# Deeper weight prefetch across blocks, a second buffer for the gate-projection product, and rescheduled statistics and normalisation of the next block's rows

A Trainium2 kernel in raw Bass, reviewed for correctness before it was run.

## The reference

~~~python
import jax, jax.numpy as jnp
from jax import lax
import numpy as np
D_MODEL = 1024
BATCH = 1
SEQ = 2048
DEPTH = 1
MIX_WIDTH = D_MODEL
WIDTH_A = MIX_WIDTH // 2
WIDTH_B = MIX_WIDTH - WIDTH_A
HEADS_A = 4
HEAD_DIM_A = WIDTH_A // HEADS_A
GROUPS_B = 4
CHUNK = 128
CONV_K = 3
PLE_DIM = 256
EPS = 1e-6
SPLITS = [WIDTH_A, WIDTH_A, WIDTH_A, WIDTH_B, WIDTH_B, WIDTH_B, WIDTH_B]
PROJ_WIDTH = sum(SPLITS)
kernel_name = "hybrid_sgu_shortconv_ple_trunk"
def rmsnorm(x, g):
    xf = x.astype(jnp.float32)
    y = xf * lax.rsqrt(jnp.mean(xf * xf, axis=-1, keepdims=True) + EPS)
    return (y * g.astype(jnp.float32)).astype(x.dtype)
def layernorm(x, g, b):
    xf = x.astype(jnp.float32)
    mu = jnp.mean(xf, axis=-1, keepdims=True)
    xc = xf - mu
    var = jnp.mean(xc * xc, axis=-1, keepdims=True)
    y = xc * lax.rsqrt(var + EPS)
    return (y * g.astype(jnp.float32) + b.astype(jnp.float32)).astype(x.dtype)
def spatial_gating(u, v, ln_g, ln_b, w_s, b_s):
    bsz, s_len, _ = v.shape
    n_chunks = s_len // CHUNK
    v = layernorm(v, ln_g, ln_b)
    vh = v.reshape(bsz, n_chunks, CHUNK, HEADS_A, HEAD_DIM_A)
    mask = jnp.tril(jnp.ones((CHUNK, CHUNK), dtype=w_s.dtype))
    ws = w_s * mask[None]
    mixed = jnp.einsum('hts,bnshd->bnthd', ws, vh)
    mixed = mixed + jnp.transpose(b_s)[None, None, :, :, None]
    return u * mixed.reshape(bsz, s_len, WIDTH_A)
def gated_short_conv(h, gate_b, gate_c, conv_w):
    s_len = h.shape[1]
    xc = gate_c * h
    xp = jnp.pad(xc, ((0, 0), (CONV_K - 1, 0), (0, 0)))
    y = xp[:, 0:s_len] * conv_w[:, 0]
    for k in range(1, CONV_K):
        y = y + xp[:, k:k + s_len] * conv_w[:, k]
    return gate_b * y
def setup_inputs(seed: int = 0) -> dict:
    key = jax.random.key(seed)
    ks = jax.random.split(key, 16)
    f32 = jnp.float32
    x = jax.random.normal(ks[0], (BATCH, SEQ, D_MODEL), f32)
    p = jax.random.normal(ks[1], (DEPTH, BATCH, SEQ, PLE_DIM), f32)
    norm_g = 1.0 + 0.02 * jax.random.normal(ks[2], (DEPTH, D_MODEL), f32)
    w_in = jax.random.normal(ks[3], (DEPTH, D_MODEL, PROJ_WIDTH), f32) * D_MODEL ** -0.5
    ln_v_g = 1.0 + 0.02 * jax.random.normal(ks[4], (DEPTH, WIDTH_A), f32)
    ln_v_b = 0.02 * jax.random.normal(ks[5], (DEPTH, WIDTH_A), f32)
    w_s = 0.5 * jax.random.normal(ks[6], (DEPTH, HEADS_A, CHUNK, CHUNK), f32) * CHUNK ** -0.5
    b_s = 1.0 + 0.1 * jax.random.normal(ks[7], (DEPTH, HEADS_A, CHUNK), f32)
    conv_w = jax.random.normal(ks[8], (DEPTH, WIDTH_B, CONV_K), f32) * CONV_K ** -0.5
    w_out = jax.random.normal(ks[9], (DEPTH, MIX_WIDTH, D_MODEL), f32) * MIX_WIDTH ** -0.5
    ple_norm_g = 1.0 + 0.02 * jax.random.normal(ks[10], (DEPTH, D_MODEL), f32)
    w_ple_gate = jax.random.normal(ks[11], (DEPTH, D_MODEL, D_MODEL), f32) * D_MODEL ** -0.5
    w_ple_proj = 0.5 * jax.random.normal(ks[12], (DEPTH, PLE_DIM, D_MODEL), f32) * PLE_DIM ** -0.5
    final_g = 1.0 + 0.02 * jax.random.normal(ks[13], (D_MODEL,), f32)
    return {"x": x, "p": p, "norm_g": norm_g, "w_in": w_in, "ln_v_g": ln_v_g,
            "ln_v_b": ln_v_b, "w_s": w_s, "b_s": b_s, "conv_w": conv_w,
            "w_out": w_out, "ple_norm_g": ple_norm_g, "w_ple_gate": w_ple_gate,
            "w_ple_proj": w_ple_proj, "final_g": final_g}
def reference(x, p, norm_g, w_in, ln_v_g, ln_v_b, w_s, b_s, conv_w, w_out,
              ple_norm_g, w_ple_gate, w_ple_proj, final_g):
    split_idx = list(np.cumsum(SPLITS)[:-1])
    for i in range(DEPTH):
        hn = rmsnorm(x, norm_g[i])
        proj = hn @ w_in[i]
        u_a, v_a, z_a, h_b, gb, gc, z_b = jnp.split(proj, split_idx, axis=-1)
        out_a = spatial_gating(u_a, v_a, ln_v_g[i], ln_v_b[i], w_s[i], b_s[i]) * jax.nn.silu(z_a)
        out_b = gated_short_conv(h_b, gb, gc, conv_w[i]) * jax.nn.silu(z_b)
        x = x + jnp.concatenate([out_a, out_b], axis=-1) @ w_out[i]
        gate = jax.nn.sigmoid(rmsnorm(x, ple_norm_g[i]) @ w_ple_gate[i])
        x = x + gate * (p[i] @ w_ple_proj[i])
    return rmsnorm(x, final_g)
_drawn_inputs = setup_inputs
def setup_inputs(seed=0):
    import zlib
    import numpy as np
    out = dict(_drawn_inputs(seed))
    spreads = {}
    factors = {'norm_g': 3.172,
     'ln_v_g': 64.0,
     'ln_v_b': 64.0,
     'ple_norm_g': 64.0,
     'final_g': 7.519,
     'p': 7.726,
     'b_s': 5.361,
     'w_ple_gate': 8.0,
     'w_ple_proj': 7.731}
    for name, (base, spread) in spreads.items():
        noise = np.random.default_rng([zlib.crc32(name.encode()), seed]).standard_normal(out[name].shape)
        drawn = base * np.exp(spread * noise) if base else spread * noise
        out[name] = __import__('jax').numpy.asarray(drawn.astype(out[name].dtype))
    for name, factor in factors.items():
        out[name] = (out[name] * factor).astype(out[name].dtype)
    return out
~~~

## The kernel before

This version passed the check below.

Parts that the change does not touch are left out, as marked.

~~~python
from contextlib import ExitStack
import concourse.bass as bass
from concourse import mybir
P = 128
HALF = 512
F32 = mybir.dt.float32
F32R = mybir.dt.float32r
I32 = mybir.dt.int32
BF16 = mybir.dt.bfloat16
ALU = mybir.AluOpType
ACT = mybir.ActivationFunctionType
EPS = 1e-6
RSQRT_MAGIC = 0x5F3759DF
NEWTON_ROUNDS = 3
V0, T0, O0, G0, UNITS = 0, 4, 28, 36, 46
Q = 4 * UNITS
PARTS = ("z_a", "u", "h", "gate_c", "gate_b", "z_b")
O_CHUNKS = ((4, 5), (6, 7), (0, 1), (2, 3))
def unit_kind(u):
    if u < T0:
        return "V", 0, u
    if u < O0:
# ... lines 23 to 27 left out
READERS = (["act"] * 4 + ["dve", "dve", "act", "dve", "dve", "dve"] * 4 + ["dve"] * 8 + ["act"] * 16)
ACC_BANKS = 6
ACT_READS = READERS.count("act")
DVE_READS = READERS.count("dve")
def acc_index(u, tile):
    kind, a, part = unit_kind(u)
    if kind == "V":
# ... lines 35 to 42 left out
JOBS_AFTER = {
# ... lines 44 to 55 left out
JOBS = sum(len(v) for v in JOBS_AFTER.values())
PRO_JOBS = 10
def jobs_of(last):
    return [(u, job) for u in sorted(JOBS_AFTER) for job in JOBS_AFTER[u] if not (last and job[0] == "xt")]
def build(nc, x, p, norm_g, w_in, ln_v_g, ln_v_b, w_s, b_s, conv_w, w_out, ple_norm_g, w_ple_gate,
# ... lines 61 to 65 left out
    KC = d // P
    TILES = HALF // P
    BLOCKS = seq // HALF
    KP = ple // P
# ... lines 70 to 80 left out
    with ExitStack() as ctx:
        def sb(name, shape, dt):
            return ctx.enter_context(nc.sbuf_tensor(name, shape, dt))
        def sem(name):
            return ctx.enter_context(nc.semaphore(name))
# ... lines 86 to 128 left out
        acc = ctx.enter_context(nc.psum_tensor("acc", [P, ACC_BANKS, HALF], F32))
        small = ctx.enter_context(nc.psum_tensor("small", [P, 2, HALF], F32))
# ... lines 131 to 158 left out
        xn_ready = sem("xn_ready")
        x2_ready = sem("x2_ready")
        y_ready = sem("y_ready")
        rstd_ready = sem("rstd_ready")
        vec_step = sem("vec_step")
        ident_ready = sem("ident_ready")
        masked = sem("masked")
        pool_set = sem("pool_set")
        VEC_PRO, VEC_BLOCK = 23, 92
        EVENTS_PRO, EVENTS = 2, 5
        block = ctx.enter_context(nc.Block())
        def w_source(u):
            kind, a, part = unit_kind(u % UNITS)
            if kind == "V":
                return w_in_k[:, 2 * part:2 * part + 2, COLUMN0["v"]:COLUMN0["v"] + HALF]
# ... lines 174 to 183 left out
        def w_view(t, u):
            k = KC if unit_kind(u % UNITS)[0] == "T" else 2
            return t[:, u % 2, :].rearrange("p (k n) -> p k n", k=k)
        def quarter(b, u, tile=3):
            return b * Q + 4 * u + tile + 1
        def event(b, e):
            return b * EVENTS + EVENTS_PRO + e + 1
        def over_blocks(eng, body):
# ... lines 192 to 194 left out
        @block.sync
        def _(sp):
            def load_w(b, u):
                if not (isinstance(b, int) and b == 0 and u < 2):
                    sp.wait_ge(w_lo_ready, b * UNITS + u - 1)
                sp.dma_start(w_view(w_raw, u), w_source(u)).then_inc(w_landed[u % 2], 16)
            sp.sem_inc(out_stored, 16 * TILES)
            for i in range(TILES):
                sp.dma_start(x_res[:, i, :], x_tiles[0, i]).then_inc(x_first_landed[i], 16)
                if i == 1:
                    load_w(0, 0)
                    sp.dma_start(norm_b[:, :], norm_g[0:1, :].to_broadcast([P, d])).then_inc(norm_landed, 16)
            load_w(0, 1)
            sp.dma_start(uz[:, 0, :].rearrange("t (h s) -> t h s", h=heads),
                         w_s[0].rearrange("h t s -> t h s")).then_inc(const_landed, 16)
            sp.dma_start(uz[:, 1, :], b_s.rearrange("l h t -> l (h t)").to_broadcast([P, heads * P])).then_inc(const_landed, 16)
            load_w(0, 2)
            with nc.allow_non_contiguous_dma(reason="a few hundred parameters, once"):
                sp.dma_start(ln_g_c[:, :], ln_v_g[0].rearrange("(h p) -> p h", p=P)).then_inc(const_landed, 16)
                sp.dma_start(ln_b_c[:, :], ln_v_b[0].rearrange("(h p) -> p h", p=P)).then_inc(const_landed, 16)
                sp.dma_start(conv_c[:, :, :], conv_w[0].rearrange("(h p) k -> p h k", p=P)).then_inc(const_landed, 16)
                sp.dma_start(ple_c[:, :], ple_norm_g[0].rearrange("(k p) -> p k", p=P)).then_inc(const_landed, 16)
            load_w(0, 3)
            sp.dma_start(final_b[:, :], final_g.rearrange("(l n) -> l n", l=1).to_broadcast([P, d])).then_inc(const_landed, 16)
            load_w(0, 4)
            def body(b, last):
                for u in range(5, UNITS if last else UNITS + 5):
                    load_w(b, u)
                    if u == 12:
                        sp.wait_ge(out_stored, (b + 1) * (16 * TILES))
                        sp.wait_ge(xt_done, b * 8 + 8)
                        sp.dma_start(x_res[:, :, :], x_block[b]).then_inc(x_res_landed, 16)
                        sp.dma_start(p_nat[:, :, :], p_block[b]).then_inc(p_landed, 16)
                    if u == 5 and not last:
                        for i in (0, 1):
                            sp.wait_ge(xt_done, b * 8 + 6 + 2 * i)
                            sp.dma_start(x_in[:, i, :], x_tiles[b + 1, i]).then_inc(x_in_landed[i], 16)
                    if u in (31, 33) and not last:
                        i = 2 if u == 31 else 3
                        sp.wait_ge(xt_done, b * 8 + 8 + 2 * (i - 1))
                        sp.dma_start(x_in[:, i % 2, :], x_tiles[b + 1, i]).then_inc(x_in_landed[i % 2], 16)
                for i in range(TILES):
                    sp.wait_ge(y_ready, b * TILES + i + 1)
                    sp.dma_start(out_tiles[b, i], x_res[:, i, :]).then_inc(out_stored, 16)
            over_blocks(sp, body)
            sp.wait_ge(out_stored, (BLOCKS + 1) * TILES * 16)
        @block.gpsimd
        def _(pool):
            pool.memset(warm[:, 0:1], 0.0).then_inc(pool_set, 1)
            pool.memset(ident[:, :], 0.0).then_inc(pool_set, 1)
            pool.memset(xc_tail[:, :, :], 0.0).then_inc(pool_set, 1)
            pool.wait_ge(pool_set, 3)
            pool.affine_select(out=ident[:, :], in_=ident[:, :], compare_op=ALU.not_equal, fill=1.0, base=0,
                               pattern=[[-1, P]], channel_multiplier=1).then_inc(ident_ready, 1)
            for u in (0, 1):
                pool.wait_ge(w_hi_ready, u + 1)
                pool.tensor_tensor(w_lo[:, u, :], w_raw[:, u, :], w_hi[:, u, :].bitcast(F32),
                                   ALU.subtract).then_inc(w_lo_ready, 1)
            pool.wait_ge(const_landed, 16 * 7)
            wsn = uz[:, 0, :].rearrange("t (h s) -> t h s", h=heads)
            pool.affine_select(out=wsn, in_=wsn, compare_op=ALU.is_ge, fill=0.0, base=0,
                               pattern=[[0, heads], [-1, P]], channel_multiplier=1).then_inc(masked, 1)
        @block.tensor
        def _(pe):
            def product(ps, left_hi, left_lo, right_hi, right_lo, first, last):
                pe.matmul(ps, left_hi, right_hi, start=first, stop=False)
                pe.matmul(ps, left_hi, right_lo, start=False, stop=False)
                return pe.matmul(ps, left_lo, right_hi, start=False, stop=last)
            def wait_bank(b, n):
                if n >= ACC_BANKS:
                    m = n - ACC_BANKS
                    if READERS[m] == "act":
                        pe.wait_ge(acc_read_act, b * ACT_READS + ACT_READS + reads_through(m))
                    else:
                        pe.wait_ge(acc_read_dve, b * DVE_READS + reads_through(m))
                else:
                    m = max(i for i in range(len(READERS)) if i % ACC_BANKS == n)
                    pe.wait_ge(acc_read_act, b * ACT_READS + reads_through(m))
            def unit(b, u, tiles=range(TILES)):
                kind, a, part = unit_kind(u)
                pe.wait_ge(w_lo_ready, b * UNITS + u + 1)
                hi, lo = w_view(w_hi, u), w_view(w_lo, u)
                if kind == "T":
                    n = acc_index(u, 0)
                    wait_bank(b, n)
                    for k in range(KC):
                        ins = product(acc[:, n % ACC_BANKS, :], hi[:, k, :], lo[:, k, :],
                                      hn_hi[:, k, :], hn_lo[:, k, :], k == 0, k == KC - 1)
                        if k % 2:
                            ins.then_inc(quarters, 1)
                    return
                left_hi, left_lo, k0, first, last = {
                    "V": (hn_hi, hn_lo, 2 * part, part == 0, part == 3),
                    "O": (mix_hi, mix_lo, O_CHUNKS[part][0], part == 0, part == 3),
# ... lines 289 to 291 left out
                for i in tiles:
                    n = acc_index(u, i)
                    if first:
                        wait_bank(b, n)
                    for kk in range(2):
                        k, t = k0 + kk, slice(i * P, (i + 1) * P)
                        ins = product(acc[:, n % ACC_BANKS, :], left_hi[:, k, t], left_lo[:, k, t],
                                      hi[:, kk, :], lo[:, kk, :], first and kk == 0, last and kk == 1)
                    ins.then_inc(quarters, 1)
            def transposes(bank, sources, done):
# ... lines 302 to 322 left out
            pe.wait_ge(masked, 1)
            transposes(0, [uz[:, 0, h * P:(h + 1) * P] for h in range(heads)], wst_done)
            pe.wait_ge(small_read, 9)
            pe.matmul(small[:, 1, :], ones_r[:, :], wst_hi[:, :, :], start=True, stop=False)
            pe.matmul(small[:, 1, :], ones_r[:, :], wst_lo[:, :, :], start=False, stop=True).then_inc(wst_done, 1)
            def body(b, last):
                index = {job: n for n, (_, job) in enumerate(jobs_of(last))}
                def small_count(job):
                    return b * JOBS + PRO_JOBS + index[job] + 1
                for u in range(1, UNITS if last else UNITS + 1):
                    if u == UNITS:
                        pe.wait_ge(small_read, b * JOBS + PRO_JOBS + JOBS)
# ... lines 335 to 344 left out
                    for job in JOBS_AFTER.get(u, ()):
# ... lines 346 to 362 left out
                        elif what == "pt":
                            pe.wait_ge(p_landed, b * 16 + 16)
                            transposes(n % 2, [p_nat[:, t, i * P:(i + 1) * P] for t in range(TILES)], pt_done)
                        else:
                            pe.wait_ge(acc_read_dve, b * DVE_READS + reads_through(28 + 4 * half + i))
                            transposes(n % 2, [x_res[:, i, (4 * half + k) * P:(4 * half + k + 1) * P]
# ... lines 369 to 371 left out
        def _(act):
# ... lines 373 to 375 left out
            def split_hi(b, u):
                act.wait_ge(w_landed[u % 2], (b * (UNITS // 2) + u // 2 + 1) * 16)
                if not (isinstance(b, int) and b == 0 and u < 2):
                    act.wait_ge(quarters, b * Q + 4 * (u - 1))
                if unit_kind(u % UNITS)[0] == "G":
                    k = 2 * unit_kind(u)[2]
                    for kk in range(2):
                        ins = act.activation(w_view(w_hi, u)[:, kk, :], w_view(w_raw, u)[:, kk, :], ACT.Copy,
                                             scale=ple_c[:, k + kk:k + kk + 1])
                else:
                    ins = act.activation(w_hi[:, u % 2, :], w_raw[:, u % 2, :], ACT.Copy)
                ins.then_inc(w_hi_ready, 1)
            def squares(source, col, done):
                if done is not None:
                    act.wait_ge(squares_done, done)
                act.activation(square[:, :], source, ACT.Square, accum_out=sums[:, col:col + 1]).then_inc(squares_done, 1)
# ... lines 392 to 412 left out
            PRO_HI, HI_JOBS = 9, JOBS - heads
            def body(b, last):
                jobs = jobs_of(last)
                sigmoid_table()
                for slot in range(4, 50):
                    if not last or slot + 1 < UNITS:
                        split_hi(b, slot + 1)
                    kind, a, part = unit_kind(slot - 1) if slot <= UNITS else ("end", 0, 0)
                    if slot == 4:
                        for i in range(TILES):
                            act.wait_ge(quarters, quarter(b, 3, i))
                            act.activation(v_raw[:, i, :], acc[:, acc_index(3, i) % ACC_BANKS, :], ACT.Copy).then_inc(acc_read_act, 1)
                    if kind == "T":
                        bank = acc[:, acc_index(slot - 1, 0) % ACC_BANKS, :]
                        what = PARTS[part]
                        if what in ("z_a", "z_b"):
                            g = 0 if what == "z_a" else 1
                            act.wait_ge(quarters, quarter(b, slot - 1))
                            if a:
                                if g == 0:
                                    act.wait_ge(acc_read_dve, b * DVE_READS + 5 * (a - 1) + 2)
                                else:
                                    act.wait_ge(branch_ready, b * 8 + a)
                            act.activation(gate[:, g, :], bank, ACT.Sigmoid).then_inc(sigmoid_ready, 1)
                        if what == "u":
                            act.wait_ge(v_norm_ready, b * TILES + a + 1)
                            act.activation(x1_hi[:, a, :], v_raw[:, a, :], ACT.Copy).then_inc(v_hi_ready, 1)
                        if what == "h":
                            act.wait_ge(quarters, quarter(b, slot - 1))
                            if a:
                                act.wait_ge(acc_read_dve, b * DVE_READS + 5 * (a - 1) + 3)
                            act.activation(h_copy[:, :], bank, ACT.Copy).then_inc(acc_read_act, 1)
                        if what == "z_b":
                            act.wait_ge(branch_ready, b * 8 + a + 1)
                            act.activation(mix_hi[:, 4 + a, :], branch[:, a % 2, :], ACT.Copy).then_inc(branch_hi_ready, 1)
                    if kind == "P":
                        for i in range(TILES):
                            act.wait_ge(quarters, quarter(b, slot - 1, i))
                            if a:
                                act.wait_ge(x2_ready, b * 8 + i + 1)
                            act.activation(uz[:, i, :], acc[:, acc_index(slot - 1, i) % ACC_BANKS, :],
                                           ACT.Copy).then_inc(acc_read_act, 1)
                    if kind == "G" and part == 3:
                        if a == 0:
                            act.wait_ge(rstd_ready, event(b, 1 if last else 3))
                        for i in range(TILES):
                            act.wait_ge(quarters, quarter(b, slot - 1, i))
                            if 4 * a + i >= 2:
                                act.wait_ge(x2_ready, b * 8 + 4 * a + i - 1)
                            act.activation(gate[:, i % 2, :], acc[:, acc_index(slot - 1, i) % ACC_BANKS, :],
                                           ACT.Sigmoid, scale=rstd[:, C_X1 + i:C_X1 + i + 1]).then_inc(acc_read_act, 1)
                    for n, (u, (what, i, half)) in enumerate(jobs):
                        if u != slot - 1:
                            continue
                        if what == "mix":
                            act.wait_ge(branch_ready, b * 8 + 4 + i + 1)
                            act.activation(mix_hi[:, i, :], branch[:, i % 2, :], ACT.Copy).then_inc(branch_hi_ready, 1)
                        elif what == "xt":
                            act.wait_ge(xt_done, b * 8 + 8 + 2 * i + half + 1)
                            small_hi(n % 2, hn_part(hn_hi, i, half))
                        elif what == "pt":
                            act.wait_ge(pt_done, b * KP + i + 1)
                            small_hi(n % 2, pt_hi[:, i:i + 1, :])
                        else:
                            act.wait_ge(x1t_done, b * 8 + 4 * half + i + 1)
                            small_hi(n % 2, hn_part(x1_hi, i, half))
                    if slot == 8 and not last:
                        for i in (0, 1):
                            act.wait_ge(x_in_landed[i], (b * 2 + 1) * 16)
                            squares(x_in[:, i, :], C_X + i, b * 12 + 4 + i)
                    if slot == 34 and not last:
                        for i in (2, 3):
                            act.wait_ge(x_in_landed[i % 2], (b * 2 + 2) * 16)
                            squares(x_in[:, i % 2, :], C_X + i, b * 12 + 4 + i)
                    if slot == 37:
                        for i in range(TILES):
                            act.wait_ge(acc_read_dve, b * DVE_READS + 25 + i)
                            squares(x_res[:, i, :], C_X1 + i, b * 12 + 4 + (0 if last else 4) + i)
                    if slot == 47:
                        for i in range(TILES):
                            act.wait_ge(x2_ready, b * 8 + 4 + i + 1)
                            squares(x_res[:, i, :], C_X2 + i, b * 12 + 4 + (4 if last else 8) + i)
            over_blocks(act, body)
        @block.vector
        def _(dve):
            steps = [0]
            def mark(ins):
                steps[0] += 1
                ins.then_inc(vec_step, 1)
            def step(b, ins):
                mark(ins)
                wait_steps(b)
            def wait_steps(b):
                if b is None:
                    dve.wait_ge(vec_step, steps[0])
                else:
                    dve.wait_ge(vec_step, b * VEC_BLOCK + VEC_PRO + steps[0])
            def split_lo(b, u):
                dve.wait_ge(w_hi_ready, b * UNITS + u + 1)
                if unit_kind(u % UNITS)[0] == "G":
                    k = 2 * unit_kind(u)[2]
                    for kk in range(2):
                        ins = dve.scalar_tensor_tensor(
                            out=w_view(w_lo, u)[:, kk, :], in0=w_view(w_raw, u)[:, kk, :],
                            scalar=ple_c[:, k + kk:k + kk + 1], in1=w_view(w_hi, u)[:, kk, :].bitcast(F32),
                            op0=ALU.mult, op1=ALU.subtract)
                else:
                    ins = dve.tensor_tensor(w_lo[:, u % 2, :], w_raw[:, u % 2, :],
                                            w_hi[:, u % 2, :].bitcast(F32), ALU.subtract)
# ... lines 522 to 528 left out
            def mean_squares(b, c0, c1):
                step(b, dve.tensor_scalar(var[:, c0:c1], sums[:, c0:c1], 1.0 / d, EPS, ALU.mult, ALU.add))
            def rsqrt(b, c0, c1):
                y, v, t = (m[:, c0:c1] for m in (rstd, var, newton))
                step(b, dve.tensor_scalar(shifted[:, c0:c1], v.bitcast(I32), 1, None, ALU.logical_shift_right))
                step(b, dve.tensor_scalar(y.bitcast(I32), shifted[:, c0:c1], -1.0, float(RSQRT_MAGIC),
                                          ALU.mult, ALU.add))
                for r in range(NEWTON_ROUNDS):
                    step(b, dve.scalar_tensor_tensor(out=t, in0=y, scalar=-0.5, in1=y, op0=ALU.mult, op1=ALU.mult))
                    step(b, dve.tensor_tensor(t, t, v, ALU.mult))
                    ins = dve.scalar_tensor_tensor(out=y, in0=t, scalar=1.5, in1=y, op0=ALU.add, op1=ALU.mult)
                    if r < NEWTON_ROUNDS - 1:
                        step(b, ins)
                ins.then_inc(rstd_ready, 1)
            def normalise_x(tile, i):
                dve.scalar_tensor_tensor(out=tile, in0=tile, scalar=rstd[:, C_X + i:C_X + i + 1], in1=norm_b[:, :],
                                         op0=ALU.mult, op1=ALU.mult).then_inc(xn_ready, 1)
            def first_lo(i):
                for half in range(2):
                    dve.wait_ge(small_hi_ready, 2 * i + half + 1)
                    small_lo(half, hn_part(hn_hi, i, half), hn_part(hn_lo, i, half))
            step(None, dve.memset(ones_r[:, :].bitcast(F32), 1.0))
            for pair in range(2):
                c0 = C_X + 2 * pair
# ... lines 553 to 555 left out
                if pair == 0:
                    dve.wait_ge(norm_landed, 16)
                dve.wait_ge(rstd_ready, pair + 1)
                normalise_x(x_res[:, 2 * pair, :], 2 * pair)
                normalise_x(x_res[:, 2 * pair + 1, :], 2 * pair + 1)
                first_lo(2 * pair)
                if pair:
                    first_lo(3)
                else:
                    first_lo(1)
            dve.wait_ge(w_lo_ready, 2)
            dve.wait_ge(small_hi_ready, 9)
            small_lo(0, wst_hi[:, :, :], wst_lo[:, :, :])
            for u in range(2, 5):
                split_lo(0, u)
                if u == 2:
                    dve.wait_ge(wst_done, 2)
                    dve.wait_ge(const_landed, 16 * 7)
                    for h in range(heads):
                        ins = dve.scalar_tensor_tensor(
                            out=mix_add[:, h, :], in0=small[:, 1, h * P:(h + 1) * P], scalar=ln_b_c[:, h:h + 1],
                            in1=uz[:, 1, h * P:(h + 1) * P], op0=ALU.mult, op1=ALU.add)
                    ins.then_inc(small_read, 1)
            assert steps[0] == VEC_PRO
            PRO_HI, HI_JOBS = 9, JOBS - heads
            def body(b, last):
                steps[0] = 0
                jobs = jobs_of(last)
                for slot in range(4, 50):
                    if not last or slot + 1 < UNITS:
                        split_lo(b, slot + 1)
                    kind, a, part = unit_kind(slot - 1) if slot <= UNITS else ("end", 0, 0)
                    if slot == 4:
                        for i in range(TILES):
                            dve.wait_ge(acc_read_act, b * ACT_READS + ACT_READS + i + 1)
                            if i:
                                wait_steps(b)
                            mark(dve.bn_stats(bn[:, i, :], v_raw[:, i, :]))
                            if i:
                                mark(dve.bn_aggr(mean_var[:, i - 1, :], bn[:, i - 1, :]))
                        wait_steps(b)
                        mark(dve.tensor_scalar(var[:, C_V:C_V + 3], mean_var[:, 0:3, 1], EPS, None, ALU.add))
                        mark(dve.bn_aggr(mean_var[:, 3, :], bn[:, 3, :]))
                        wait_steps(b)
                        step(b, dve.tensor_scalar(var[:, C_V + 3:C_V + 4], mean_var[:, 3:4, 1], EPS, None, ALU.add))
                        rsqrt(b, C_V, C_V + 4)
                    if kind == "T":
                        bank = acc[:, acc_index(slot - 1, 0) % ACC_BANKS, :]
                        reads = b * DVE_READS + 5 * a
                        what = PARTS[part]
                        dve.wait_ge(quarters, quarter(b, slot - 1)) if what != "h" else None
                        if what == "z_a":
                            dve.wait_ge(sigmoid_ready, b * 8 + 2 * a + 1)
                            dve.tensor_tensor(gate[:, 0, :], bank, gate[:, 0, :], ALU.mult).then_inc(acc_read_dve, 1)
                        if what == "u":
                            dve.wait_ge(acc_read_dve, reads + 1)
                            dve.tensor_tensor(uz[:, a, :], bank, gate[:, 0, :], ALU.mult).then_inc(acc_read_dve, 1)
                            if a == 0:
                                dve.wait_ge(rstd_ready, event(b, 0))
                            dve.tensor_scalar(v_raw[:, a, :], v_raw[:, a, :], mean_var[:, a, 0:1],
                                              rstd[:, C_V + a:C_V + a + 1], ALU.subtract, ALU.mult).then_inc(v_norm_ready, 1)
                            dve.wait_ge(v_norm_ready, b * TILES + a + 1)
                            dve.wait_ge(v_hi_ready, b * TILES + a + 1)
                            dve.tensor_tensor(x1_lo[:, a, :], v_raw[:, a, :], x1_hi[:, a, :].bitcast(F32),
                                              ALU.subtract).then_inc(v_lo_ready, 1)
                        if what == "gate_c":
                            step(b, dve.tensor_copy(xc[:, 0:2], xc_tail[:, a, :]))
                            dve.wait_ge(acc_read_act, b * ACT_READS + ACT_READS + 4 + a + 1)
                            dve.tensor_tensor(xc[:, 2:], bank, h_copy[:, :], ALU.mult).then_inc(acc_read_dve, 1)
                            dve.wait_ge(acc_read_dve, reads + 3)
                            step(b, dve.tensor_scalar(conv[:, :], xc[:, 0:HALF], conv_c[:, a, 0:1], None, ALU.mult))
                            for k in (1, 2):
                                step(b, dve.scalar_tensor_tensor(out=conv[:, :], in0=xc[:, k:k + HALF],
                                                                 scalar=conv_c[:, a, k:k + 1], in1=conv[:, :],
                                                                 op0=ALU.mult, op1=ALU.add))
                            step(b, dve.tensor_copy(xc_tail[:, a, :], xc[:, HALF:HALF + 2]))
                        if what == "gate_b":
                            dve.tensor_tensor(conv[:, :], bank, conv[:, :], ALU.mult).then_inc(acc_read_dve, 1)
                        if what == "z_b":
                            dve.wait_ge(sigmoid_ready, b * 8 + 2 * a + 2)
                            dve.tensor_tensor(gate[:, 1, :], bank, gate[:, 1, :], ALU.mult).then_inc(acc_read_dve, 1)
                            dve.wait_ge(acc_read_dve, reads + 5)
                            dve.tensor_tensor(branch[:, a % 2, :], gate[:, 1, :], conv[:, :], ALU.mult).then_inc(branch_ready, 1)
                            dve.wait_ge(branch_ready, b * 8 + a + 1)
                            dve.wait_ge(branch_hi_ready, b * 8 + a + 1)
                            dve.tensor_tensor(mix_lo[:, 4 + a, :], branch[:, a % 2, :], mix_hi[:, 4 + a, :].bitcast(F32),
                                              ALU.subtract).then_inc(branch_lo_ready, 1)
                    if kind == "O" and part == 3:
                        if a == 0:
                            dve.wait_ge(x_res_landed, b * 16 + 16)
                        for i in range(TILES):
                            dve.wait_ge(quarters, quarter(b, slot - 1, i))
                            xh = x_res[:, i, a * HALF:(a + 1) * HALF]
                            dve.tensor_tensor(xh, acc[:, acc_index(slot - 1, i) % ACC_BANKS, :], xh, ALU.add).then_inc(acc_read_dve, 1)
                    if kind == "G" and part == 3:
                        for i in range(TILES):
                            dve.wait_ge(acc_read_act, b * ACT_READS + ACT_READS + 12 + 8 * a + i + 1)
                            step(b, dve.tensor_tensor(uz[:, i, :], gate[:, i % 2, :], uz[:, i, :], ALU.mult))
                            xh = x_res[:, i, a * HALF:(a + 1) * HALF]
                            dve.tensor_tensor(xh, uz[:, i, :], xh, ALU.add).then_inc(x2_ready, 1)
                    hi_jobs = 0
                    for n, (u, (what, i, half)) in enumerate(jobs):
                        if u == slot - 1:
                            if what == "mix":
                                br = branch[:, i % 2, :]
                                dve.wait_ge(mix_done, b * heads + i + 1)
                                dve.scalar_tensor_tensor(
                                    out=br.rearrange("p (c t) -> p c t", c=TILES),
                                    in0=small[:, n % 2, :].rearrange("p (c t) -> p c t", c=TILES),
                                    scalar=ln_g_c[:, i:i + 1],
                                    in1=mix_add[:, i:i + 1, :].to_broadcast([P, TILES, P]),
                                    op0=ALU.mult, op1=ALU.add).then_inc(small_read, 1)
                                dve.wait_ge(small_read, b * JOBS + PRO_JOBS + n + 1)
                                dve.tensor_tensor(br, br, uz[:, i, :], ALU.mult).then_inc(branch_ready, 1)
                                dve.wait_ge(branch_ready, b * 8 + 4 + i + 1)
                                dve.wait_ge(branch_hi_ready, b * 8 + 4 + i + 1)
                                dve.tensor_tensor(mix_lo[:, i, :], br, mix_hi[:, i, :].bitcast(F32),
                                                  ALU.subtract).then_inc(branch_lo_ready, 1)
                            else:
                                dve.wait_ge(small_hi_ready, b * HI_JOBS + PRO_HI + hi_jobs + 1)
                                if what == "pt":
                                    small_lo(n % 2, pt_hi[:, i:i + 1, :], pt_lo[:, i:i + 1, :])
                                else:
                                    th, tl = (hn_hi, hn_lo) if what == "xt" else (x1_hi, x1_lo)
                                    small_lo(n % 2, hn_part(th, i, half), hn_part(tl, i, half))
                        if what != "mix":
                            hi_jobs += 1
                    if not last:
                        if slot in (11, 35):
                            c0 = C_X if slot == 11 else C_X + 2
                            dve.wait_ge(squares_done, b * 12 + 4 + (2 if slot == 11 else 4))
                            mean_squares(b, c0, c0 + 2)
                            rsqrt(b, c0, c0 + 2)
                        if slot in (29, 30, 40, 41):
                            i = {29: 0, 30: 1, 40: 2, 41: 3}[slot]
                            if i in (0, 2):
                                dve.wait_ge(rstd_ready, event(b, 1 + i // 2))
                            normalise_x(x_in[:, i % 2, :], i)
                    if slot == 38:
                        dve.wait_ge(squares_done, b * 12 + 4 + (4 if last else 8))
                        mean_squares(b, C_X1, C_X1 + 4)
                        rsqrt(b, C_X1, C_X1 + 4)
                    if slot == 47:
                        dve.wait_ge(squares_done, b * 12 + 4 + (8 if last else 12))
                        mean_squares(b, C_X2, C_X2 + 4)
                        rsqrt(b, C_X2, C_X2 + 4)
                    if slot == 49:
                        dve.wait_ge(rstd_ready, event(b, 2 if last else 4))
                        for i in range(TILES):
                            dve.scalar_tensor_tensor(out=x_res[:, i, :], in0=x_res[:, i, :],
                                                     scalar=rstd[:, C_X2 + i:C_X2 + i + 1], in1=final_b[:, :],
                                                     op0=ALU.mult, op1=ALU.mult).then_inc(y_ready, 1)
                if not last:
                    assert steps[0] == VEC_BLOCK, steps[0]
            over_blocks(dve, body)
_INS = ["x", "p", "norm_g", "w_in", "ln_v_g", "ln_v_b", "w_s", "b_s", "conv_w", "w_out", "ple_norm_g",
        "w_ple_gate", "w_ple_proj", "final_g"]
def kernel(**inputs):
    import numpy as _np
    import concourse.bacc as _bacc
    from concourse import mybir as _mybir
# ... lines 717 to 719 left out
    for name in _INS:
        a = _np.ascontiguousarray(inputs[name])
        arrays[f"in_{name}_dram"] = a
        args.append(nc.dram_tensor(f"in_{name}_dram", a.shape, _mybir.dt.from_np(a.dtype), kind="ExternalInput").ap())
    out = nc.dram_tensor("out_dram", inputs["x"].shape, _mybir.dt.float32, kind="ExternalOutput").ap()
# ... lines 725 to 728 left out
~~~

## The change

The change lets the sync engine run the weight loads three units further ahead, so that a block's output stores no longer sit in front of the next block's units 5 to 7. The second half of the `P` product is drained into `v_raw`, idle by then, so ScalarE need not wait for VectorE to finish with `uz`. The squares, reciprocal roots and normalisation of the next block's `x` rows move to other slots to balance VectorE, and the `rstd_ready` event numbers are renumbered to match.

~~~diff
--- before.py
+++ after.py
@@ -215,18 +215,19 @@
                 sp.dma_start(conv_c[:, :, :], conv_w[0].rearrange("(h p) k -> p h k", p=P)).then_inc(const_landed, 16)
                 sp.dma_start(ple_c[:, :], ple_norm_g[0].rearrange("(k p) -> p k", p=P)).then_inc(const_landed, 16)
             load_w(0, 3)
             sp.dma_start(final_b[:, :], final_g.rearrange("(l n) -> l n", l=1).to_broadcast([P, d])).then_inc(const_landed, 16)
-            load_w(0, 4)
+            for u in range(4, 8):
+                load_w(0, u)
             def body(b, last):
-                for u in range(5, UNITS if last else UNITS + 5):
+                for u in range(8, UNITS if last else UNITS + 8):
                     load_w(b, u)
                     if u == 12:
                         sp.wait_ge(out_stored, (b + 1) * (16 * TILES))
                         sp.wait_ge(xt_done, b * 8 + 8)
                         sp.dma_start(x_res[:, :, :], x_block[b]).then_inc(x_res_landed, 16)
                         sp.dma_start(p_nat[:, :, :], p_block[b]).then_inc(p_landed, 16)
-                    if u == 5 and not last:
+                    if u == 8 and not last:
                         for i in (0, 1):
                             sp.wait_ge(xt_done, b * 8 + 6 + 2 * i)
                             sp.dma_start(x_in[:, i, :], x_tiles[b + 1, i]).then_inc(x_in_landed[i], 16)
                     if u in (31, 33) and not last:
@@ -447,15 +448,13 @@
                             act.activation(mix_hi[:, 4 + a, :], branch[:, a % 2, :], ACT.Copy).then_inc(branch_hi_ready, 1)
                     if kind == "P":
                         for i in range(TILES):
                             act.wait_ge(quarters, quarter(b, slot - 1, i))
-                            if a:
-                                act.wait_ge(x2_ready, b * 8 + i + 1)
-                            act.activation(uz[:, i, :], acc[:, acc_index(slot - 1, i) % ACC_BANKS, :],
+                            act.activation((uz, v_raw)[a][:, i, :], acc[:, acc_index(slot - 1, i) % ACC_BANKS, :],
                                            ACT.Copy).then_inc(acc_read_act, 1)
                     if kind == "G" and part == 3:
                         if a == 0:
-                            act.wait_ge(rstd_ready, event(b, 1 if last else 3))
+                            act.wait_ge(rstd_ready, event(b, 1 if last else 2))
                         for i in range(TILES):
                             act.wait_ge(quarters, quarter(b, slot - 1, i))
                             if 4 * a + i >= 2:
                                 act.wait_ge(x2_ready, b * 8 + 4 * a + i - 1)
@@ -475,9 +474,9 @@
                             small_hi(n % 2, pt_hi[:, i:i + 1, :])
                         else:
                             act.wait_ge(x1t_done, b * 8 + 4 * half + i + 1)
                             small_hi(n % 2, hn_part(x1_hi, i, half))
-                    if slot == 8 and not last:
+                    if slot == 10 and not last:
                         for i in (0, 1):
                             act.wait_ge(x_in_landed[i], (b * 2 + 1) * 16)
                             squares(x_in[:, i, :], C_X + i, b * 12 + 4 + i)
                     if slot == 34 and not last:
@@ -649,11 +648,12 @@
                             dve.tensor_tensor(xh, acc[:, acc_index(slot - 1, i) % ACC_BANKS, :], xh, ALU.add).then_inc(acc_read_dve, 1)
                     if kind == "G" and part == 3:
                         for i in range(TILES):
                             dve.wait_ge(acc_read_act, b * ACT_READS + ACT_READS + 12 + 8 * a + i + 1)
-                            step(b, dve.tensor_tensor(uz[:, i, :], gate[:, i % 2, :], uz[:, i, :], ALU.mult))
+                            pp = (uz, v_raw)[a][:, i, :]
+                            step(b, dve.tensor_tensor(pp, gate[:, i % 2, :], pp, ALU.mult))
                             xh = x_res[:, i, a * HALF:(a + 1) * HALF]
-                            dve.tensor_tensor(xh, uz[:, i, :], xh, ALU.add).then_inc(x2_ready, 1)
+                            dve.tensor_tensor(xh, pp, xh, ALU.add).then_inc(x2_ready, 1)
                     hi_jobs = 0
                     for n, (u, (what, i, half)) in enumerate(jobs):
                         if u == slot - 1:
                             if what == "mix":
@@ -680,17 +680,16 @@
                                     small_lo(n % 2, hn_part(th, i, half), hn_part(tl, i, half))
                         if what != "mix":
                             hi_jobs += 1
                     if not last:
-                        if slot in (11, 35):
+                        if slot in (11, 39):
                             c0 = C_X if slot == 11 else C_X + 2
                             dve.wait_ge(squares_done, b * 12 + 4 + (2 if slot == 11 else 4))
                             mean_squares(b, c0, c0 + 2)
                             rsqrt(b, c0, c0 + 2)
-                        if slot in (29, 30, 40, 41):
-                            i = {29: 0, 30: 1, 40: 2, 41: 3}[slot]
+                        for i in {17: (0,), 23: (1,), 40: (2, 3)}.get(slot, ()):
                             if i in (0, 2):
-                                dve.wait_ge(rstd_ready, event(b, 1 + i // 2))
+                                dve.wait_ge(rstd_ready, event(b, 1 + i))
                             normalise_x(x_in[:, i % 2, :], i)
                     if slot == 38:
                         dve.wait_ge(squares_done, b * 12 + 4 + (4 if last else 8))
                         mean_squares(b, C_X1, C_X1 + 4)
~~~

## The check

The check is the build for the chip, then a run in the instruction-level simulator with its race detector on. The run must end, and the outputs must be finite and agree with the reference within bounds. The ways it can end:

A. it passes
B. a data race: two accesses to the same memory (SBUF, PSUM or DRAM) that nothing orders, a PSUM bank conflict among them
C. a semaphore race: a wait that different increments can meet, or an increment or clear that is not ordered with a wait and can change what the wait sees
D. deadlock or hang: instructions wait on each other for ever, whether the build finds the cycle, the simulator stops, or the run times out
E. NaN or inf turns up in an output or on the way
F. wrong values: finite, but they differ from the reference by more than the check allows
G. a read of memory that was never written or still holds another tile's data, or an access out of bounds
H. the build refuses the kernel: no space, an operand or instruction that the hardware rules do not allow, or a check of the builder such as low-precision accumulation
I. the chip stops the program with an error

## The review, before the run

Numbers used: BLOCKS=4, UNITS=46, TILES=4, EVENTS=5, ACT_READS=24, DVE_READS=28.

**Weight prefetch (deadlock risk).** `load_w(b, u)` waits for `w_lo_ready` >= `b * UNITS + u - 1`, which means unit u-2 has been split.
- In the prologue, units 4 to 7 wait for 3, 4, 5 and 6. GpSimd supplies 2, VectorE's prologue reaches 5, and its slot 4 supplies the sixth through `split_lo(b, 5)`. Nothing before that point needs a later SP instruction.
- At a block's end, SP now loads units 46 to 53 before its stores. Unit 53 needs unit 51 split, which happens in VectorE's slot 4 of the following block.
- That split needs ScalarE's `split_hi` of unit 51, its landed load (issued before 53), and PE through the next block's unit 3. None of these waits on `out_stored`. The four `y_ready` increments come earlier, at slot 49, so the stores go out at once.
- The ranges tile exactly: 0..7, then 8..53 per ordinary block, then 8..45 in the last. Unit parity survives because 46 is even. Two loads on one `w_landed[u % 2]` are never in flight together.
- `u == 8`, `12`, `31` and `33` each occur once per trip. The final `out_stored` count stays 64 + 4·64 = 320.

**`v_raw` as the second product buffer (race risk, least trusted).** ScalarE writes it in slot 42, at unit 41.
- Earlier users include the normalise (`v_norm_ready`, which ScalarE waits on itself) and the `x1_lo` subtract, whose last instance is in slot 24.
- The subtract increments `v_lo_ready`. PE's mix product reads `x1_lo`, so it must follow the subtract. PE then reaches unit 41 in program order, and ScalarE waits on `quarter(b, slot - 1, i)`. The chain closes.
- VectorE reads it at slot 46 after `acc_read_act` reaches 24b+24+20+i+1. The 20 is V 4 + h 4 + P 4 + G 4 + P 4, so all second-half `P` drains are included.
- The next block's slot 4 overwrites `v_raw`. In slot 47 ScalarE has already waited for `x2_ready` up to `b * 8 + 8`, and that increment sits on the add that reads `pp`.
- The in-place product is a `step`, so the add's read after write on the same engine is ordered.
- Shape fits: both tensors are indexed `[:, i, :]` with 512 columns and four tiles.

**Removed `x2_ready` wait.** It protected `uz`, which the second half no longer writes. Gate reuse has its own wait, `b * 8 + 4 * a + i - 1`, so `gate[:, 0]` at a=1, i=0 still waits for count 3.

**`rstd_ready` events.** In an ordinary block the order is now V (slot 4) = 0, x pair 0 (slot 11) = 1, X1 (slot 38) = 2, x pair 1 (slot 39) = 3, X2 (slot 47) = 4.
- ScalarE's gate waits for event 2. Normalise waits for `1 + i`, giving 1 and 3. Slot 49 waits for 4. All match.
- The last block still has V, X1, X2 = 0, 1, 2.
- The adjacent reciprocal roots in slots 38 and 39 use disjoint columns.

**`squares_done`.** ScalarE's order is unchanged: two, two, four, four. Slot 11 waits for 4+2, slot 39 for 4+4, slot 38 for 4+8. Moving the first pair from slot 8 to slot 10 still puts it ahead of VectorE's slot 11.

**`x_in`.** Tiles 0 and 1 are normalised at slots 17 and 23, after their squares. Tiles 2 and 3 reuse the buffers only after `xt_done` passes 8b+10 and 8b+12, so earlier normalisation cannot be overwritten. `xn_ready` still rises in order 0, 1, 2, 3. Tile 2 keeps slot 40 and tile 3 moves earlier, so PE's transposes gain no new wait cycle.

**Other checks.**
- The number of `step` and `mark` calls per block is unchanged, so the `VEC_BLOCK` assertion holds.
- The x_res reload still waits for `out_stored`; delayed stores only delay it.
- There is no new allocation, PSUM bank, dtype or arithmetic.

Chances: A 91%, B 3%, C 1%, D 2%, E 0.5%, F 1.5%, G 0.5%, H 0.5%, I 0%.
Forecast: A.

## The result

The version passed the check.

## An earlier try

An earlier version of this change failed with a data race:

~~~text
RaceCondition: Single-core race (core 0)
READ(rstd) without proper synchronization with prior op WRITE(rstd) which is DVE instruction #234, but this READ is only synchronized with DVE instructions through #233.
Prior Instruction I-5387 : DVE TensorScalarPtr wait:S[vec_step]>=R[DVE_tmp_5384] out=[dt.float32@rstd_set+6:[[16, 128], [1, 2]]] in=[dt.float32@newton_set+6:[[16, 128], [1, 2]], 1.5, dt.float32@rstd_set+6:[[16, 128], [1, 2]]] op0=AluOpType.add reverse0=False op1=AluOpType.mult reverse1=False apply_transpose=False is_tensor_scalar_addr=False is_scalar_tensor_tensor=True is_tensor_tensor_scan=False negate_second_output=False  update:S[rstd_ready]++1
Current Instruction I-5395 : DVE TensorScalarPtr wait:S[rstd_ready]>=R[DVE_tmp_5392] out=[dt.float32@x_in_set:[[2048, 128], [1, 1024]]] in=[dt.float32@x_in_set:[[2048, 128], [1, 1024]], dt.float32@rstd_set+6:[[16, 128], [1, 1]], dt.float32@norm_b_set:[[1024, 128], [1, 1024]]] op0=AluOpType.mult reverse0=False op1=AluOpType.mult reverse1=False apply_transpose=False is_tensor_scalar_addr=False is_scalar_tensor_tensor=True is_tensor_tensor_scan=False negate_second_output=False  update:S[xn_ready]++1
~~~

From that version to this one:

~~~diff
--- before.py
+++ after.py
@@ -447,19 +447,19 @@
                             act.wait_ge(branch_ready, b * 8 + a + 1)
                             act.activation(mix_hi[:, 4 + a, :], branch[:, a % 2, :], ACT.Copy).then_inc(branch_hi_ready, 1)
                     if kind == "P":
                         for i in range(TILES):
                             act.wait_ge(quarters, quarter(b, slot - 1, i))
                             act.activation((uz, v_raw)[a][:, i, :], acc[:, acc_index(slot - 1, i) % ACC_BANKS, :],
                                            ACT.Copy).then_inc(acc_read_act, 1)
                     if kind == "G" and part == 3:
                         if a == 0:
-                            act.wait_ge(rstd_ready, event(b, 1 if last else 3))
+                            act.wait_ge(rstd_ready, event(b, 1 if last else 2))
                         for i in range(TILES):
                             act.wait_ge(quarters, quarter(b, slot - 1, i))
                             if 4 * a + i >= 2:
                                 act.wait_ge(x2_ready, b * 8 + 4 * a + i - 1)
                             act.activation(gate[:, i % 2, :], acc[:, acc_index(slot - 1, i) % ACC_BANKS, :],
                                            ACT.Sigmoid, scale=rstd[:, C_X1 + i:C_X1 + i + 1]).then_inc(acc_read_act, 1)
                     for n, (u, (what, i, half)) in enumerate(jobs):
                         if u != slot - 1:
                             continue
@@ -682,19 +682,19 @@
                             hi_jobs += 1
                     if not last:
                         if slot in (11, 39):
                             c0 = C_X if slot == 11 else C_X + 2
                             dve.wait_ge(squares_done, b * 12 + 4 + (2 if slot == 11 else 4))
                             mean_squares(b, c0, c0 + 2)
                             rsqrt(b, c0, c0 + 2)
                         for i in {17: (0,), 23: (1,), 40: (2, 3)}.get(slot, ()):
                             if i in (0, 2):
-                                dve.wait_ge(rstd_ready, event(b, 1 + i // 2))
+                                dve.wait_ge(rstd_ready, event(b, 1 + i))
                             normalise_x(x_in[:, i % 2, :], i)
                     if slot == 38:
                         dve.wait_ge(squares_done, b * 12 + 4 + (4 if last else 8))
                         mean_squares(b, C_X1, C_X1 + 4)
                         rsqrt(b, C_X1, C_X1 + 4)
                     if slot == 47:
                         dve.wait_ge(squares_done, b * 12 + 4 + (8 if last else 12))
                         mean_squares(b, C_X2, C_X2 + 4)
                         rsqrt(b, C_X2, C_X2 + 4)
~~~

## Which parts matter

Each of these was run through the same check:

- the change without its part at lines 451 to 457 (from `if a:`) of the kernel before: gave wrong values ("output 0 (1, 2048, 1024): relative error 1.440e-01 (under 2e-2 is asked for); farthest at (0, 513, 609): 4.7300124168396 for -14.130091667175293")
- the change without its part at lines 653 to 655 (from `step(b, dve.tensor_tensor(uz[:, i, :], gate[:, i % 2, :], uz[:, i, :],`) of the kernel before: gave wrong values ("output 0 (1, 2048, 1024): relative error 1.758e-01 (under 2e-2 is asked for); farthest at (0, 0, 597): 13.243203163146973 for -11.296012878417969")
- the change without its part at lines 684 to 692 (from `if slot in (11, 35):`) of the kernel before: passed the check

## Why

**Event numbers.** `rstd_ready` counts reciprocal roots in VectorE's program order. In an ordinary block the new order is V at slot 4 (event 0), the first pair of `x` tiles at slot 11 (1), X1 at slot 38 (2), the second pair at slot 39 (3) and X2 at slot 47 (4).

The old order had the second pair at slot 35, ahead of X1. Events 2 and 3 have therefore changed places. The version now asks for `event(b, 1 + i)`, which is 1 for tile 0 and 3 for tile 2.

The earlier try shows the slip. It kept `event(b, 1 + i // 2)`, so tile 2 waited for event 2, which X1 already satisfies at slot 38. The writer named in the message is the last Newton step of `rsqrt`. Only `ins.then_inc(rstd_ready, 1)` marks that step, since `step` skips it in the last round. No other wait covered it, hence "only synchronized with DVE instructions through #233". Being on the same engine did not excuse it.

The same try had ScalarE's gate wait for event 3. By the new order that wait is late but safe, because event 3 follows X1.

**ScalarE's event is not the gate's only order.** The run without the slot changes passed. There event 2 is the second pair at slot 35, so the gate's wait no longer names X1.

By the code, the order then comes from PE. The gate waits for `quarter(b, slot - 1, i)` of unit 40, and PE takes that unit only after `pe.wait_ge(w_lo_ready, b * UNITS + u + 1)`. VectorE splits unit 40 at slot 39, after X1's root at slot 38. VectorE's line that increments `w_lo_ready` is left out, so this path is a reading that agrees with the run.

**Second product buffer.** The change of destination and the change of reader belong together.
- With ScalarE still draining into `uz`, VectorE multiplied what `v_raw` held before, and the relative error was 1.440e-01.
- With VectorE still reading `uz`, it took the first half's already gated product, and the error was 1.758e-01.
- The farthest elements, columns 609 and 597, lie in the second half.

The write into `v_raw` at slot 42 follows the last `x1_lo` subtract that reads `v_raw` (slot 24), because unit 41's weights are split at slot 40, after it. VectorE's reads wait for `acc_read_act` at 12 + 8 + i + 1 within the block. The next block's write follows ScalarE's own `act.wait_ge(x2_ready, b * 8 + 4 + i + 1)` at slot 47. The multiply is a `step`, so the add after it sees its result.

**Weight loads.** `w_raw` has two slots (`u % 2`), and each load after the first two waits for unit u-2 to be split. What moves is mainly the place of the stores in SP's order. Units 0 to 7, then 8 to 53, then 8 to 45 leave no gap. Unit 53 waits for unit 51's split, made at VectorE's slot 4 of the next block, and nothing on that path waits for `out_stored`.

Leaving the `x_in` loads at `u == 5` would have dropped them, since the loop now starts at 8, and ScalarE would wait on `x_in_landed` for ever (not run).

**Not settled.** No run isolates the load change or the move of the squares to slot 10. No run isolates the removed `x2_ready` wait from the change of destination.

## On a chip

No chip run and no timing is shown, so neither the gain nor the behaviour under real engine and DMA timing is known. The Trainium skill's page "VectorE: DVE Perf Modes" reports stale same-engine reads of a per-partition scalar on trn2 between consecutive ops with no semaphore between them, and that one intervening op also removed them. In the earlier try the split of unit 41 at slot 40 stands between the writer and the reader, so whether that try would have read stale values on silicon is not known.

## The review in hindsight

The forecast was right, and the deciding step was listing the reciprocal roots in their new program order and checking the consumers of the events that moved: "ScalarE's gate waits for event 2. Normalise waits for `1 + i`, giving 1 and 3." The earlier try failed at the last of those numbers, the 3 for tile 2. The `acc_read_act` count of 20 for the second half and the `x2_ready` chain into the next block also stand.

Two points were thinner. The review gave the least trust to `v_raw`, while the earlier try failed in the event numbering. It did not say that the last Newton step lacks a `step`, which is why a wrong event number for tile 2 at slot 40 has no second wait behind it.

It also closed the `x1_lo` read through PE's mix product, whose lines are left out. The path through unit 41's weight split at slot 40 shows more of its waits in the printed code, though VectorE's increment of `w_lo_ready` is left out too.

## What to carry to other kernels

When producers that bump one counting semaphore change places in program order, renumber every wait on it by listing the new order, and check which column or buffer each ordinal now stands for. A wait that a neighbour's earlier increment already meets does not order the later write it was meant for, even within one engine. When a buffer is exchanged for another, move its writer and all its readers together, then re-derive the order against the new buffer's earlier and later users.
